# A change to a kernel

A Trainium2 kernel in Tile. Each change is traced through the code before it is run; then its result is given, and at the end why.

## The inputs

From the reference program:

~~~python
D_MODEL = 1024
BATCH = 1
SEQ = 512
DEPTH = 2
N_A = DEPTH // 2
N_B = DEPTH - N_A
MEM_LEN = 256
MEM_HEADS = 4
MEM_DH = D_MODEL // (2 * MEM_HEADS)
MEM_WIDTH = MEM_HEADS * MEM_DH
GLA_HEADS = 4
GLA_DV = D_MODEL // (2 * GLA_HEADS)
GLA_DK = GLA_DV // 2
GLA_QK = GLA_HEADS * GLA_DK
GLA_V = GLA_HEADS * GLA_DV
GLA_RANK = 16
GLA_TAU = 16.0
GLA_CHUNK = 64
NSA_HEADS = 8
NSA_GROUPS = 2
NSA_HPG = NSA_HEADS // NSA_GROUPS
NSA_DH = D_MODEL // (2 * NSA_HEADS)
NSA_WIDTH = NSA_HEADS * NSA_DH
KV_WIDTH = NSA_GROUPS * NSA_DH
CMP_BLOCK = 32
CMP_STRIDE = 16
CMP_HIDDEN = 256
SEL_BLOCK = 64
SEL_TOPN = 16
WINDOW = 512
Q_BLOCK = 128
FFN_DIM = ((8 * D_MODEL // 3 + 127) // 128) * 128
CONV_WIDTH = 3
EPS = 1e-6
A_PROJ = 2 * GLA_QK + 2 * GLA_V + GLA_RANK + MEM_WIDTH
B_PROJ = NSA_WIDTH + 3 * NSA_HEADS + MEM_WIDTH
SHARED_KV_PROJ = 6 * KV_WIDTH
F32 = jnp.float32
DEPTH_2 = 1
D_MIX = D_MODEL
SC_WIDTH = D_MIX // 4
SC_GROUPS = 4
SC_KERNEL = 3
GDN_WIDTH = D_MIX // 2
def setup_inputs(seed=0):
    out = dict(first_inputs(seed))
    for name, value in second_inputs(seed + 1).items():
        if name != "x":
            out[name + "_2"] = value
    return out
def setup_inputs(seed=0):
    import zlib
    import numpy as np
    out = dict(_drawn_inputs(seed))
    spreads = {}
    factors = {'g_mem': 8.0,
     'conv_b': 6.011,
     'a_b_alpha': 8.0,
     'a_g_head': 4.194,
     'g_kv': 8.0,
     'pe_k': 8.0,
     'w_norm_mix_2': 2.681,
     'w_gdn_norm_2': 28.567,
     'w_norm_ffn_2': 12.223,
     'w_norm_final_2': 7.743,
     'g_ffn': 3.217,
     'pe_v': 8.0}
    for name, (base, spread) in spreads.items():
        noise = np.random.default_rng([zlib.crc32(name.encode()), seed]).standard_normal(out[name].shape)
        drawn = base * np.exp(spread * noise) if base else spread * noise
        out[name] = __import__('jax').numpy.asarray(drawn.astype(out[name].dtype))
    for name, factor in factors.items():
        out[name] = (out[name] * factor).astype(out[name].dtype)
    return out
~~~

## The kernel

This version passes the check below. Parts that the changes do not touch are left out, as marked.

~~~python
import math
from contextlib import contextmanager
import numpy as np
import concourse.bacc as bacc
import concourse.bass as bass
import concourse.tile as tile
from concourse import mybir
from concourse.bass_utils import run_bass_kernel_spmd
F32 = mybir.dt.float32
F32R = mybir.dt.float32r
AF = mybir.ActivationFunctionType
ALU = mybir.AluOpType
AX = mybir.AxisListType
PSUM = bass.MemoryType.PSUM
P = 128
T = 512
D = 1024
KC = 8
FF = 2816
NJ = FF // P
EPS = 1e-6
CHUNKS = ((0, 6), (6, 12), (12, 17), (17, 22))
NEG = -1.0e30
def unit_list():
    u = []
    full = tuple(range(KC))
    def f(key, src, l, cols):
        u.append((key, src, l, full, cols, P))
    def t(key, src, l, cols):
        u.append((key + (0,), src, l, (0, 1, 2, 3), cols, len(cols)))
        u.append((key + (1,), src, l, (4, 5, 6, 7), cols, len(cols)))
# ... lines 32 to 83 left out
def unit_map():
    m, off = {}, 0
    for key, src, l, kcs, cols, width in unit_list():
        m[key] = (off, len(kcs), width)
        off += P * len(kcs) * width
    return m, off
VEC = (("gmix", 16), ("gffn", 16), ("gmem", 16), ("gkv", 8), ("gfin", 8), ("wn2", 8), ("wf2", 8),
       ("wfin2", 8), ("cw", 132), ("cb", 44), ("fc2", 132), ("sconv", 6), ("gconv", 48),
       ("ghead", 1), ("gdnn", 1), ("pek", 16), ("pev", 16), ("alog", 16), ("dtb", 16))
CST = (("ident", 128), ("masks", 1024), ("tri", 128), ("strict", 128), ("nlow", 128),
       ("nones", 128), ("negm", 128))
CPH = (("mlev", 1152), ("alibi", 512), ("cdist", 128), ("qsc", 4))
SMALL = (("walpha", 256), ("wck2", 128), ("wcv2", 128))
def offsets(spec):
    m, o = {}, 0
    for n, w in spec:
        m[n] = (o, w)
        o += w
    return m, o
def constants():
# ... lines 104 to 106 left out
    masks = np.zeros((P, 8, P))
    mlev = np.zeros((P, 9, P))
    for l in range(7):
        h = 64 >> l
        blk, up = i // (2 * h), (i // h) % 2
        masks[:, l] = (blk[:, None] == blk[None, :]) & (up[:, None] == 0) & (up[None, :] == 1)
        mid = blk * 2 * h + h
        a = i[:, None]
        hi = (a >= mid[None, :]) & (a <= i[None, :]) & (up[None, :] == 1)
        lo = (a > i[None, :]) & (a < mid[None, :]) & (up[None, :] == 0)
        mlev[:, l] = (hi | lo) / 16.0
    masks[:, 7] = np.eye(P)
    mlev[:, 7] = (i[:, None] <= i[None, :]) / 16.0
    mlev[:, 8] = (i[:, None] > i[None, :]) / 16.0
    c["masks"], c["mlev"] = masks.reshape(P, -1), mlev.reshape(P, -1)
    c["tri"] = i[:, None] <= i[None, :]
    c["strict"] = i[:, None] < i[None, :]
# ... lines 124 to 134 left out
    c["qsc"] = 0.125 * 2.0 ** (np.arange(4)[None, :] + 4 * (i[:, None] >= 64) + 1.0)
    cat = lambda spec: np.concatenate([np.asarray(c[n], np.float32).reshape(P, w) for n, w in spec], axis=1)
    return cat(CST), cat(CPH)
def layout(inp):
# ... lines 139 to 142 left out
    wp = np.zeros(total, np.float32)
    for key, src, l, kcs, cols, width in unit_list():
        w = x[src] if l is None else x[src][l]
        off = m[key][0]
        v = wp[off:off + P * len(kcs) * width].reshape(P, len(kcs), width)
        v[:, :, :len(cols)] = w.reshape(-1, P, w.shape[-1])[list(kcs)][:, :, cols].transpose(1, 0, 2)
    col = lambda a: np.asarray(a, np.float32).reshape(-1, P).T
    rep = lambda a: np.broadcast_to(np.tile(np.asarray(a, np.float32).reshape(-1), 4)[None, :], (P, 16))
    pe = lambda a: a.reshape(16, P).T
    vec = {"gmix": col(x["g_mix"]), "gffn": col(x["g_ffn"]), "gmem": col(x["g_mem"]), "gkv": col(x["g_kv"]),
# ... lines 153 to 156 left out
           "pev": pe(x["pe_v"]), "alog": rep(x["gdn_a_log_2"]), "dtb": rep(x["gdn_dt_bias_2"])}
    vec = np.concatenate([vec[n].reshape(P, w) for n, w in VEC], axis=1)
    wal = np.zeros((P, 256), np.float32)
    wal[:16] = x["a_w_alpha"][0]
    wal[16] = x["a_b_alpha"][0]
    w2 = lambda a: a.reshape(2, P, 64).transpose(1, 0, 2).reshape(P, P)
    small = np.concatenate([wal, w2(x["w_ck2"]), w2(x["w_cv2"])], axis=1)
    ck = lambda a: a.reshape(4, 4, P, 256).transpose(0, 2, 1, 3).reshape(4, P, 1024)
    wc1 = np.stack([ck(x["w_ck1"]), ck(x["w_cv1"])])
# ... lines 166 to 169 left out
    return {k: np.ascontiguousarray(v, dtype=np.float32) for k, v in out.items()}
class Net:
    def __init__(self, tc, ins, out):
        self.tc, self.nc, self.ins, self.out = tc, tc.nc, ins, out
        nc = self.nc
        self.V, self.A, self.G, self.PE = nc.vector, nc.scalar, nc.gpsimd, nc.tensor
        self.umap = unit_map()[0]
        self.voff, self.nv = offsets(VEC)
        self.coff, self.ncst = offsets(CST)
        self.n = 0
        self.flip = 0
        pool = lambda name, bufs, **k: tc.tile_pool(name=name, bufs=bufs, **k)
        self.pools = (pool("keep", 1), pool("wpool", 3), pool("xr", 16), pool("tiny", 6))
        self.stag, self.ptag = "s", "aux"
    def __enter__(self):
        self.keep, self.wpool, self.xr, self.tiny = [p.__enter__() for p in self.pools]
        return self
    def __exit__(self, *a):
        for p in reversed(self.pools):
            p.__exit__(*a)
    @contextmanager
    def phase(self, name, sbuf, psum):
        self.sbufs, self.pbufs = sbuf, psum
        with self.tc.tile_pool(name=name + "_s", bufs=1, reuse_waits="tile") as self.scr, \
                self.tc.tile_pool(name=name + "_p", bufs=1, space=PSUM, reuse_waits="tile") as self.ps:
            yield
    @contextmanager
    def stream(self, stag, ptag):
        old = self.stag, self.ptag
        self.stag, self.ptag = stag, ptag
        yield
        self.stag, self.ptag = old
    def on(self, stag, ptag, gen):
        it = iter(gen)
        while True:
            with self.stream(stag, ptag):
                try:
                    next(it)
                except StopIteration as e:
                    return e.value
            yield
    def name(self, s):
        self.n += 1
        return f"{s}{self.n}"
    def s(self, shape=(P, T), tag=None, bufs=None):
        tag = tag or self.stag
        return self.scr.tile(list(shape), F32, tag=tag, name=self.name(tag), bufs=bufs or self.sbufs[tag])
    def r(self, shape=(P, T), tag=None, bufs=None):
        return self.s(shape, tag, bufs).bitcast(F32R)
    def xsplit(self, src, gain):
        h = self.xr.tile([P, T], F32R, tag="xr", name=self.name("xh"))
        l = self.xr.tile([P, T], F32R, tag="xr", name=self.name("xl"))
        return self.split(src, gain, pair=(h, l))
    def t(self, shape, tag="t", bufs=None):
        tag = self.stag + tag
        return self.tiny.tile(list(shape), F32, tag=tag, name=self.name(tag), bufs=bufs)
    def p(self, shape=(P, T), tag=None):
        tag = tag or self.ptag
        return self.ps.tile(list(shape), F32, tag=tag, name=self.name(tag), bufs=self.pbufs[tag])
    def mm(self):
        return self.p(tag="mm")
    def v(self, name, i=0, n=1):
        o = self.voff[name][0] + i
        return self.vec[:, o:o + n]
    def c(self, name):
        o, w = self.coff[name]
        return self.cst[:, o:o + w]
    def phase_const(self, name):
        o, w = offsets(CPH)[0][name]
        t = self.s((P, w), "c_" + name, 1)
        self.nc.sync.dma_start(out=t, in_=self.ins["cph"][:, o:o + w])
        return t
    def setup(self):
        nc, sync = self.nc, self.nc.sync
        self.x = [self.keep.tile([P, T], F32, name=f"x{k}") for k in range(KC)]
        self.vec = self.keep.tile([P, self.nv], F32, name="vec")
        self.small = self.keep.tile([P, 512], F32, name="small")
        self.cst = self.keep.tile([P, self.ncst], F32, name="cst")
        sync.dma_start(out=self.vec, in_=self.ins["vec"])
        for k in range(KC):
            (sync if k % 2 else nc.scalar).dma_start(out=self.x[k], in_=self.ins["xT"][k])
        self.A.dma_start(out=self.cst, in_=self.ins["cst"])
        self.A.dma_start(out=self.small, in_=self.ins["small"])
        self.ident = self.c("ident")
        self.masks = self.c("masks").rearrange("p (l t) -> p l t", l=8)
        self.ones = self.keep.tile([P, 1], F32, name="ones")
        self.G.memset(self.ones, 1.0)
    def weights(self, *key):
        off, nk, width = self.umap[key]
        n = nk * width
        raw = self.wpool.tile([P, 1024], F32, tag="raw", name=self.name("raw"), bufs=4)
        hi = self.wpool.tile([P, 1024], F32R, tag="whi", name=self.name("whi"), bufs=3)
        lo = self.wpool.tile([P, 1024], F32R, tag="wlo", name=self.name("wlo"), bufs=3)
        self.nc.sync.dma_start(out=raw[:, :n], in_=self.ins["wp"][off:off + P * n].rearrange("(p n) -> p n", p=P))
        self.A.activation(out=hi[:, :n], in_=raw[:, :n], func=AF.Copy)
        self.V.tensor_tensor(out=lo[:, :n], in0=raw[:, :n], in1=hi[:, :n].bitcast(F32), op=ALU.subtract)
        view = lambda t: t[:, :n].rearrange("p (k w) -> p k w", k=nk)
        return view(hi), view(lo)
    def acc3(self, out, wh, wl, xh, xl, first, last):
        mm = self.PE.matmul
        mm(out=out, lhsT=wh, rhs=xh, start=first, stop=False)
        mm(out=out, lhsT=wh, rhs=xl, start=False, stop=False)
        mm(out=out, lhsT=wl, rhs=xh, start=False, stop=last)
    def proj(self, key, xs, n=T):
        wh, wl = self.weights(*key)
        ps = self.mm()
        nk = wh.shape[1]
        for k in range(nk):
            self.acc3(ps[:, :n], wh[:, k], wl[:, k], xs[k][0], xs[k][1], k == 0, k == nk - 1)
        return ps
    def proj_tok(self, key, xs, nt):
        ps = [self.p((P, 2, 256), tag="mm") for _ in range(nt // 2)]
# ... lines 282 to 295 left out
    def split(self, src, gain=None, n=T, lo_eng=None, pair=None):
        h, l = pair or (self.r()[:, :n], self.r()[:, :n])
        if gain is None:
            self.A.activation(out=h, in_=src, func=AF.Copy)
            (lo_eng or self.V).tensor_tensor(out=l, in0=src, in1=h.bitcast(F32), op=ALU.subtract)
        else:
            self.A.activation(out=h, in_=src, func=AF.Copy, scale=gain)
            self.V.scalar_tensor_tensor(out=l, in0=src, scalar=gain, in1=h.bitcast(F32), op0=ALU.mult,
                                        op1=ALU.subtract)
        return h, l
    def table(self):
        self.tc.keep_in_program_order(self.nc.scalar.preload_act_table_set("natural_log_exp_and_others"))
    def sigmoid(self, out, src):
        self.A.activation(out=out, in_=src, func=AF.Abs)
        self.A.activation(out=out, in_=out, func=AF.Exp, scale=-1.0)
        self.A.activation(out=out, in_=out, func=AF.Ln, bias=1.0)
        self.V.scalar_tensor_tensor(out=out, in0=src, scalar=0.0, in1=out, op0=ALU.min, op1=ALU.subtract)
        self.A.activation(out=out, in_=out, func=AF.Exp)
    def silu(self, x, eng=None):
        g = self.s(x.shape)
        self.sigmoid(g, x)
        (eng or self.V).tensor_tensor(out=x, in0=x, in1=g, op=ALU.mult)
    def rsqrt(self, src, shape, scale, eps):
        v, y, w = self.t(shape, "rs_v"), self.t(shape, "rs_y"), self.t(shape, "rs_w")
        self.V.tensor_scalar(out=v, in0=src, scalar1=scale, scalar2=eps, op0=ALU.mult, op1=ALU.add)
        self.A.activation(out=w, in_=v, func=AF.Ln)
        self.A.activation(out=y, in_=w, func=AF.Exp, scale=-0.5)
        self.V.tensor_tensor(out=w, in0=y, in1=y, op=ALU.mult)
        self.V.tensor_tensor(out=w, in0=w, in1=v, op=ALU.mult)
        self.V.tensor_scalar(out=w, in0=w, scalar1=-0.5, scalar2=1.5, op0=ALU.mult, op1=ALU.add)
        o = self.t(shape, "rs_o", bufs=8)
        self.V.tensor_tensor(out=o, in0=y, in1=w, op=ALU.mult)
        return o
    def bcast(self, cols, ps=None):
        ps = self.p() if ps is None else ps
        for t, c in enumerate(cols):
            self.PE.transpose(ps[:, t * P:(t + 1) * P], c.to_broadcast([P, P]), self.ident)
        return ps
    def square_sum(self, tiles, scales=None, n=T, adds=None):
        acc = None
# ... lines 336 to 347 left out
    def col_sum(self, acc, n=T):
        ps = self.p()
        for t in range(n // P):
            self.PE.matmul(out=ps[:, t:t + 1], lhsT=acc[:, t * P:(t + 1) * P], rhs=self.ones, start=True, stop=True)
        return ps[:, :n // P]
    def rstd(self, acc, n=T):
        return self.rsqrt(self.col_sum(acc, n), [P, n // P], 1.0 / D, EPS)
    def spread(self, rs, n=T):
        ps = self.bcast([rs[:, t:t + 1] for t in range(n // P)])
        R = self.s()[:, :n]
        self.V.tensor_copy(R, ps[:, :n])
        return R
    def row_rstd(self, sqs, scale, eps):
        n = len(sqs)
        ps = self.p()
        for i, q in enumerate(sqs):
            for t in range(4):
                self.PE.matmul(out=ps[:, t * n + i:t * n + i + 1], lhsT=q[:, t * P:(t + 1) * P], rhs=self.ones,
                               start=True, stop=True)
        return self.rsqrt(ps[:, :4 * n], [P, 4 * n], scale, eps)
    def stack(self, src, g, n=T):
        a, b = slice(64 * g, 64 * g + 64), slice(64 - 64 * g, 128 - 64 * g)
        o = self.r()[:, :n]
        self.A.activation(out=o[a], in_=src[a], func=AF.Copy)
        self.V.tensor_tensor(out=o[b], in0=src[a], in1=o[a].bitcast(F32), op=ALU.subtract)
        return o
    def twice(self, src, g, h, l):
        a, b = slice(64 * g, 64 * g + 64), slice(64 - 64 * g, 128 - 64 * g)
        self.A.activation(out=h[a], in_=src[a], func=AF.Copy)
        self.V.tensor_tensor(out=l[a], in0=src[a], in1=h[a].bitcast(F32), op=ALU.subtract)
        self.A.activation(out=h[b], in_=src[a], func=AF.Copy)
        self.V.tensor_copy(l[b], l[a].bitcast(F32))
    def mem_kv(self, l):
        M = 256
        xs = []
        acc = None
# ... lines 384 to 402 left out
        if l == 0:
            self.G.tensor_tensor(out=acc[:, :M], in0=acc[:, :M], in1=acc[:, M:], op=ALU.add)
            self.mem_rs = self.keep.tile([P, 2], F32, name="mem_rs")
            self.V.tensor_copy(self.mem_rs, self.rstd(acc, M))
            self.mem_R = self.keep.tile([P, M], F32, name="mem_R")
# ... lines 408 to 423 left out
    def mem_head(self, h, q, mk, mv):
        M = 256
        kT = mk[h // 2][:, h % 2]
        pt = [self.s(), self.s()]
        for half in range(2):
            ps = self.p((P, 2, M))
            mx, sm = self.t([P, 2], "mx"), self.t([P, 2], "sm")
            for i in range(2):
                t = 2 * half + i
                self.PE.matmul(out=ps[:, i], lhsT=q[:, t * P:(t + 1) * P], rhs=kT, start=True, stop=True)
            self.V.tensor_reduce(out=mx, in_=ps, axis=AX.X, op=ALU.max, negate=True)
            e = self.s((P, 2, M))
            for i in range(2):
# ... lines 437 to 446 left out
            for m in range(2):
                self.V.tensor_copy(pt[m][:, half * M:(half + 1) * M], pp[:, m])
        po = self.p()
        for m in range(2):
            self.PE.matmul(out=po, lhsT=mv[m][:, h * P:(h + 1) * P], rhs=pt[m], start=m == 0, stop=m == 1)
        return self.split(po)
    def mem_attend(self, l, name, xs, R):
        mk, mv = yield from self.mem_kv(l)
        out = []
        for h in range(4):
            ps = self.proj((name, h), xs)
            q = self.s()
            self.V.scalar_tensor_tensor(out=q, in0=ps, scalar=P ** -0.5, in1=R, op0=ALU.mult, op1=ALU.mult)
            yield
            out.append(self.mem_head(h, q, mk, mv))
            yield
        return out
    def gla(self, xs, R, rs):
        V, A, G, PE = self.V, self.A, self.G, self.PE
        ident = self.ident
        ps = self.proj(("galr",), xs)
        alr = self.s()[:32]
        G.memset(alr, 1.0)
        V.tensor_tensor(out=alr[:16], in0=ps[:16], in1=R[:16], op=ALU.mult)
        q, k = [], []
        for i in range(2):
            ps = self.proj(("gq", i), xs)
            q.append(self.s())
            V.scalar_tensor_tensor(out=q[i], in0=ps, scalar=0.125, in1=R, op0=ALU.mult, op1=ALU.mult)
            ps = self.proj(("gk", i), xs)
            k.append(self.s())
            V.tensor_tensor(out=k[i], in0=ps, in1=R, op=ALU.mult)
        la = []
        wal = self.small[:17, 0:256]
        for half in range(2):
# ... lines 482 to 490 left out
            h, lo = self.r((P, 2, 256)), self.r((P, 2, 256))
            A.activation(out=h, in_=e, func=AF.Copy)
            V.tensor_tensor(out=lo, in0=e, in1=h.bitcast(F32), op=ALU.subtract)
            la += [(h[:, i], lo[:, i]) for i in range(2)]
        ml = self.s((P, 9, P), "E").rearrange("p l t -> p (l t)")
        o, w = offsets(CPH)[0]["mlev"]
        self.nc.sync.dma_start(out=ml, in_=self.ins["cph"][:, o:o + w])
        mlev = self.scr.tile([P, 1152], F32R, tag="mlev", name="mlev", bufs=1)
        V.tensor_copy(mlev, ml)
        v = [self.s() for _ in range(4)]
        for i in range(2):
            pss = self.proj_tok(("gv", i), xs, 4)
            for t in range(4):
                A.activation(out=v[t][:, i * 256:(i + 1) * 256], in_=pss[t // 2][:, t % 2], func=AF.Copy,
                             scale=rs[:, t:t + 1])
        yield
        outs, rss = [], []
        for p in range(2):
            S = None
            po = [self.p(tag="acc") for _ in range(2)]
            for t in range(4):
                tok = slice(t * P, (t + 1) * P)
                E = self.s((P, 9, P), "E")
                el = self.t([P, 1], "el")
                for g in range(3):
                    ps = self.p((P, 3, P))
                    rhs = mlev[:, g * 384:(g + 1) * 384]
                    sl = slice(p * P, (p + 1) * P)
                    PE.matmul(out=ps, lhsT=la[t][0][:, sl], rhs=rhs, start=True, stop=False)
                    PE.matmul(out=ps, lhsT=la[t][1][:, sl], rhs=rhs, start=False, stop=True)
                    A.activation(out=E[:, 3 * g:3 * g + 3], in_=ps, func=AF.Exp)
                V.tensor_copy(el, E[:, 7, P - 1:])
                for l in range(7):
                    h = 64 >> l
                    f = lambda ap: ap.rearrange("p (b u h) -> p b u h", u=2, h=h)
                    e = f(E[:, l])
                    V.tensor_tensor(out=e[:, :, 1], in0=e[:, :, 1], in1=f(q[p][:, tok])[:, :, 1], op=ALU.mult)
                    G.tensor_tensor(out=e[:, :, 0], in0=e[:, :, 0], in1=f(k[p][:, tok])[:, :, 0], op=ALU.mult)
                V.tensor_tensor(out=E[:, 7], in0=E[:, 7], in1=q[p][:, tok], op=ALU.mult)
                V.tensor_tensor(out=E[:, 8], in0=E[:, 8], in1=k[p][:, tok], op=ALU.mult)
                for hh in range(2):
                    rows = slice(64 * hh, 64 * hh + 64)
                    hd = 2 * p + hh
                    am = self.s((P, 8, P), "am")
                    for g in range(2):
                        ps = self.p((P, 4, P))
                        for l in range(4):
                            lv = 4 * g + l
                            a, b = (E[rows, lv],) * 2 if lv < 7 else (k[p][rows, tok], q[p][rows, tok])
                            PE.matmul(out=ps[:, l], lhsT=a, rhs=b, start=True, stop=True)
                        V.tensor_tensor(out=am[:, 4 * g:4 * g + 4], in0=ps, in1=self.masks[:, 4 * g:4 * g + 4],
                                        op=ALU.mult)
                    G.tensor_tensor(out=am[:, 0:4], in0=am[:, 0:4], in1=am[:, 4:8], op=ALU.add)
                    G.tensor_tensor(out=am[:, 0:2], in0=am[:, 0:2], in1=am[:, 2:4], op=ALU.add)
                    G.tensor_tensor(out=am[:, 0], in0=am[:, 0], in1=am[:, 1], op=ALU.add)
                    o = po[hh][:, tok]
                    PE.matmul(out=o, lhsT=v[t][:, hd * P:(hd + 1) * P], rhs=am[:, 0], start=True, stop=S is None)
                    if S is not None:
                        PE.matmul(out=o, lhsT=S[rows], rhs=E[rows, 7], start=False, stop=True)
                if t == 3:
                    break
                pk = self.p((P, P))
                PE.transpose(pk, E[:, 8], ident)
                kt = self.s((P, P), "kt", 2)
                A.activation(out=kt, in_=pk, func=AF.Copy)
                pS = self.p((P, P))
                for hh in range(2):
                    rows = slice(64 * hh, 64 * hh + 64)
                    hd = 2 * p + hh
                    PE.matmul(out=pS[rows], lhsT=kt[:, rows], rhs=v[t][:, hd * P:(hd + 1) * P], start=True, stop=True)
                Sn = self.s((P, P), "S", 3)
                if S is None:
                    V.tensor_copy(Sn, pS)
                else:
                    V.scalar_tensor_tensor(out=Sn, in0=S, scalar=el, in1=pS, op0=ALU.mult, op1=ALU.add)
                S = Sn
                yield
            sqs = []
            for hh in range(2):
                o, sq = self.s(), self.s()
                A.activation(out=sq, in_=po[hh], func=AF.Square)
                V.tensor_copy(o, po[hh])
                outs.append(o)
                sqs.append(sq)
            rss.append(self.row_rstd(sqs, 1.0 / P, EPS))
            yield
        return outs, rss
    def gated_norm(self, outs, cols, gain, gates):
        cat = []
        for h in range(4):
            pb = self.bcast(cols[h])
            o = outs[h]
            self.V.scalar_tensor_tensor(out=o, in0=o, scalar=gain, in1=pb, op0=ALU.mult, op1=ALU.mult)
            self.V.tensor_tensor(out=o, in0=o, in1=gates[h], op=ALU.mult)
            cat.append(self.split(o, lo_eng=self.G))
        return cat
    def silu_gates(self, name, xs, R):
        out = []
        for i in range(4):
            ps = self.proj((name, i), xs)
            z = self.s()
            self.V.tensor_tensor(out=z, in0=ps, in1=R, op=ALU.mult)
            self.silu(z, self.G)
            out.append(z)
            yield
        return out
    def fill_a(self, xs, R):
        m = yield from self.mem_attend(0, "amq", xs, R)
        yield from self.add_proj("ao", 0, m)
        return (yield from self.silu_gates("gr", xs, R))
    def fill_b(self, xs, R):
        m = yield from self.mem_attend(1, "bmq", xs, R)
        yield from self.add_proj("bo", 0, m)
    def merge(self, *gens, rates=None):
        out, live = [None] * len(gens), list(range(len(gens)))
        while live:
            for i in list(live):
                for _ in range(rates[i] if rates else 1):
                    try:
                        next(gens[i])
                    except StopIteration as e:
                        out[i] = e.value
                        live.remove(i)
                        break
        return out
    def add_proj(self, name, part, cat, done=None):
        for u in range(4):
            wh, wl = self.weights(name, part, u)
            for i in range(2):
                o = 2 * u + i
                ps = self.mm()
                c = slice(i * P, (i + 1) * P)
                for k in range(4):
                    self.acc3(ps, wh[:, k, c], wl[:, k, c], cat[k][0], cat[k][1], k == 0, k == 3)
                self.V.tensor_tensor(out=self.x[o], in0=self.x[o], in1=ps, op=ALU.add)
                if done is not None:
                    done(o)
            yield
    def conv(self, src, taps, width, bias=None, out=None):
        V = self.V
        o = self.s() if out is None else out
        if bias is None:
            V.tensor_scalar(out=o, in0=src[:, 0:T], scalar1=taps(0), scalar2=None, op0=ALU.mult)
        else:
            V.tensor_scalar(out=o, in0=src[:, 0:T], scalar1=taps(0), scalar2=bias, op0=ALU.mult, op1=ALU.add)
        for j in range(1, width):
            V.scalar_tensor_tensor(out=o, in0=src[:, j:j + T], scalar=taps(j), in1=o, op0=ALU.mult, op1=ALU.add)
        return o
    def padded(self, ps, R, width):
        w = width - 1
        t = self.s((P, 520), "pad")
        self.G.memset(t[:, 0:w], 0.0)
        self.V.tensor_tensor(out=t[:, w:w + T], in0=ps, in1=R, op=ALU.mult)
        return t[:, :w + T]
    def ffn(self, b, xs, R, done):
        V, A, G = self.V, self.A, self.G
        def pair(j):
            pa = self.proj(("up", b, j, 0), xs)
            pad = self.padded(pa, R, 3)
            if b < 2:
                c = self.conv(pad, lambda i: self.v("cw", (3 * b + i) * NJ + j), 3, self.v("cb", b * NJ + j))
            else:
                c = self.conv(pad, lambda i: self.v("fc2", 2 * NJ * i + j), 3)
            A.activation(out=c, in_=c, func=AF.Silu)
            pb = self.proj(("up", b, j, 1), xs)
            if b < 2:
                G.tensor_tensor(out=c, in0=c, in1=R, op=ALU.mult)
                V.tensor_tensor(out=c, in0=pb, in1=c, op=ALU.mult)
            else:
                pad = self.padded(pb, R, 3)
                w = self.conv(pad, lambda i: self.v("fc2", 2 * NJ * i + NJ + j), 3)
                G.tensor_tensor(out=c, in0=c, in1=w, op=ALU.mult)
            return self.split(c, lo_eng=self.G)
        def down(ci, gs):
            for o in range(KC):
                ps = self.proj(("dn", b, ci, o), gs)
                V.tensor_tensor(out=self.x[o], in0=self.x[o], in1=ps, op=ALU.add)
                if ci == len(CHUNKS) - 1:
                    done(o)
        held = None
        for ci, (j0, j1) in enumerate(CHUNKS):
            gs = [pair(j0)]
            if held is not None:
                down(*held)
            gs += [pair(j) for j in range(j0 + 1, j1)]
            held = (ci, gs)
        down(*held)
    def feeder(self, gains, square=True, sq_scale=None):
        st = {"xs": [[] for _ in gains], "acc": None}
        def done(o):
            for i, g in enumerate(gains):
                st["xs"][i].append(self.xsplit(self.x[o], g(o)))
            if not square:
                return
            sq = self.s()
            if sq_scale is None:
                self.A.activation(out=sq, in_=self.x[o], func=AF.Square)
            else:
                self.A.activation(out=sq, in_=self.x[o], func=AF.Square, scale=sq_scale(o))
            if st["acc"] is None:
                st["acc"] = sq
            else:
                self.G.tensor_tensor(out=st["acc"], in0=st["acc"], in1=sq, op=ALU.add)
        return st, done
    def compress(self, kv):
        V, A, PE = self.V, self.A, self.PE
        flat = []
        for src, pe in zip(kv, ("pek", "pev")):
            F = [self.s((P, 8, 64)) for _ in range(2)]
# ... lines 700 to 710 left out
        for u in range(4):
            w = []
            for i in range(2):
                w.append(self.wpool.tile([P, 4, 256], F32, tag="raw", name=self.name("raw"), bufs=4))
# ... lines 715 to 720 left out
        hT = []
# ... lines 722 to 739 left out
    def nsa(self, xs, R, rs):
        V, A, G, PE = self.V, self.A, self.G, self.PE
# ... lines 742 to 762 left out
        VSW = self.s((P, 4, 256), "VSW")
# ... lines 764 to 781 left out
        VC = self.s((64, 64), "VC", 1)
        V.tensor_copy(VC, pv)
        yield
        ps = self.proj(("gl",), xs)
        glr = self.s()
        V.tensor_tensor(out=glr[:24], in0=ps[:24], in1=R[:24], op=ALU.mult)
# ... lines 788 to 790 left out
        gates = self.s((P, 4, 8, 3), "gates", 1)
# ... lines 792 to 794 left out
        def scores(j, Q, qt):
# ... lines 796 to 834 left out
            return ec, es
        def values(qt, ec, es, po):
            tok = slice(qt * P, qt * P + P)
            pt = self.p((64, P), "tp")
# ... lines 839 to 860 left out
        for j in range(4):
# ... lines 862 to 864 left out
            Q = [self.stack(t, hh) for hh in range(2)]
# ... lines 866 to 893 left out
    def stick(self, xs, R, rs):
        V, A, G, PE = self.V, self.A, self.G, self.PE
        low = self.keep.tile([P, 2, P], F32R, name="low")
# ... lines 897 to 955 left out
    def gdn_gates(self, xs, R):
        V, A, PE = self.V, self.A, self.PE
        ps = self.proj(("gab",), xs)
        row = self.s()
        V.tensor_tensor(out=row[:8], in0=ps[:8], in1=R[:8], op=ALU.mult)
# ... lines 961 to 963 left out
        k = lambda n: self.keep.tile([P, 16], F32, name=n)
        f = lambda ap: ap.rearrange("p (c h) -> p c h", c=4)
        x, g, e, beta = k("g_x"), k("g_g"), k("g_e"), k("g_beta")
        V.tensor_tensor(out=f(x), in0=pt[:, :, 0:4], in1=f(self.v("dtb", 0, 16)), op=ALU.add)
        A.activation(out=e, in_=x, func=AF.Abs)
        A.activation(out=e, in_=e, func=AF.Exp, scale=-1.0)
        A.activation(out=e, in_=e, func=AF.Ln, bias=1.0)
        V.scalar_tensor_tensor(out=x, in0=x, scalar=0.0, in1=e, op0=ALU.max, op1=ALU.add)
        A.activation(out=g, in_=self.v("alog", 0, 16), func=AF.Exp)
        V.scalar_tensor_tensor(out=g, in0=x, scalar=-1.0, in1=g, op0=ALU.mult, op1=ALU.mult)
# ... lines 974 to 977 left out
        PE.matmul(out=pc[:, 0], lhsT=self.c("tri"), rhs=g, start=True, stop=True)
        PE.matmul(out=pc[:, 1], lhsT=self.c("nones"), rhs=g, start=True, stop=True)
        Gc, nG, eG, tot, tail = k("g_c"), k("g_n"), k("g_eg"), k("g_tot"), k("g_tail")
        V.tensor_copy(Gc, pc[:, 0])
        V.tensor_scalar(out=nG, in0=pc[:, 0], scalar1=-1.0, scalar2=None, op0=ALU.mult)
        V.scalar_tensor_tensor(out=tail, in0=pc[:, 1], scalar=-1.0, in1=nG, op0=ALU.mult, op1=ALU.add)
        A.activation(out=tail, in_=tail, func=AF.Exp)
        A.activation(out=tot, in_=pc[:, 1], func=AF.Exp, scale=-1.0)
        A.activation(out=eG, in_=Gc, func=AF.Exp)
        V.tensor_tensor(out=eG, in0=eG, in1=beta, op=ALU.mult)
        return Gc, nG, eG, tot, tail, beta
    def gdn_head(self, h, xs, R, gt):
        V, A, G, PE = self.V, self.A, self.G, self.PE
# ... lines 991 to 1003 left out
        sq = []
# ... lines 1005 to 1008 left out
        rs = self.row_rstd(sq, 1.0, EPS)
        yield
        pb = self.bcast([rs[:, 2 * t:2 * t + 1] for t in range(4)])
        V.scalar_tensor_tensor(out=q, in0=q, scalar=P ** -0.5, in1=pb, op0=ALU.mult, op1=ALU.mult)
        pb = self.bcast([rs[:, 2 * t + 1:2 * t + 2] for t in range(4)])
        V.tensor_tensor(out=k, in0=k, in1=pb, op=ALU.mult)
        pb = self.bcast([col(beta, c) for c in range(4)])
        kb = self.s()
        V.tensor_tensor(out=kb, in0=k, in1=pb, op=ALU.mult)
        pg = self.bcast([col(Gc, c) for c in range(4)])
        DT, eg = self.s(), self.s()
        A.activation(out=eg, in_=pg, func=AF.Exp)
# ... lines 1021 to 1024 left out
        A.activation(out=DT, in_=DT, func=AF.Exp)
        yield
        hf = lambda: [self.s((P, 256), "h") for _ in range(2)]
        U, AT = hf(), self.s()
        ps = self.p()
# ... lines 1030 to 1036 left out
        two = lambda f: [f(slice(c * P, c * P + P)) for c in range(2)]
        W = hf()
# ... lines 1039 to 1042 left out
        tok = []
# ... lines 1044 to 1063 left out
        kt, vt = tok
        Wb, wT = hf(), hf()
        row = lambda a, i: a[:, h::4][:, 2 * i:2 * i + 2].unsqueeze(2).to_broadcast([P, 2, P])
        for i in range(2):
            V.tensor_tensor(out=c2(Wb[i]), in0=c2(W[i]), in1=row(beta, i), op=ALU.mult)
            G.tensor_tensor(out=c2(W[i]), in0=c2(W[i]), in1=row(beG, i), op=ALU.mult)
            pw = self.p((P, 256))
            two(lambda s: PE.matmul(out=pw[:, s], lhsT=kt[:, 256 * i + s.start:256 * i + s.stop], rhs=W[i][:, s],
                                    start=True, stop=True))
            A.activation(out=wT[i], in_=pw, func=AF.Copy, scale=-1.0)
        yield
        S = None
        po = self.p(tag="acc")
        for c in range(4):
            s = slice(c * P, c * P + P)
            s2 = slice(c % 2 * P, c % 2 * P + P)
            pn = self.p((P, P))
            PE.matmul(out=pn, lhsT=Wb[c // 2][:, s2], rhs=vt[:, s], start=True, stop=S is None)
            if S is not None:
                PE.matmul(out=pn, lhsT=wT[c // 2][:, s2], rhs=S, start=False, stop=True)
            vn = self.s((P, P), "vn")
            V.tensor_copy(vn, pn)
            if c < 3:
                vs = self.s((P, P), "vn")
                A.activation(out=vs, in_=pn, func=AF.Copy, scale=col(tail, c))
            yield
            if c < 3:
                pS = self.p((P, P))
                PE.matmul(out=pS, lhsT=kt[:, s], rhs=vs, start=True, stop=True)
                Sn = self.s((P, P), "S")
                if S is None:
                    V.tensor_copy(Sn, pS)
                else:
                    V.scalar_tensor_tensor(out=Sn, in0=S, scalar=col(tot, c), in1=pS, op0=ALU.mult, op1=ALU.add)
            PE.matmul(out=po[:, s], lhsT=vn, rhs=AT[:, s], start=True, stop=S is None)
            if S is not None:
                PE.matmul(out=po[:, s], lhsT=S, rhs=eg[:, s], start=False, stop=True)
            S = Sn
            yield
        o, sq = self.s(), self.s()
        A.activation(out=sq, in_=po, func=AF.Square)
        V.tensor_copy(o, po)
        rs = self.row_rstd([sq], 1.0 / P, EPS)
        return o, [rs[:, t:t + 1] for t in range(4)]
    def gdn_rest(self, k, v, q, eg, DT, AT, out):
        four = lambda f: [f(slice(c * P, c * P + P)) for c in range(4)]
        ps = self.p()
        four(lambda sl: self.PE.matmul(out=ps[:, sl], lhsT=k[:, sl], rhs=q[:, sl], start=True, stop=True))
        self.V.tensor_tensor(out=AT, in0=ps, in1=DT, op=ALU.mult)
        self.G.tensor_tensor(out=eg, in0=eg, in1=q, op=ALU.mult)
        yield
        for a in (k, v):
            ps = self.p()
            four(lambda sl: self.PE.transpose(ps[:, sl], a[:, sl], self.ident))
            out.append(self.s())
            self.A.activation(out=out[-1], in_=ps, func=AF.Copy)
            yield
    def heads(self, xs, R, gt, lag):
# ... lines 1122 to 1130 left out
                        live.discard(h)
            tick += 1
            yield
        return out
    def fill_c(self, xs, R, rs):
        a = yield from self.stick(xs, R, rs)
        b = yield from self.short_conv(xs, R)
        yield from self.add_proj("mo", 0, b + a)
        return (yield from self.silu_gates("dz", xs, R))
    def run(self):
        V = self.V
        seq = lambda g: self.merge(g)[0]
        with self.phase("a", {"s": 22, "f": 15, "E": 3, "am": 2}, {"mm": 3, "aux": 3, "acc": 2}):
            self.setup()
            self.table()
            st, done = self.feeder([lambda o: self.v("gmix", o)])
            for o in range(KC):
                done(o)
            xs = st["xs"][0]
            rs = self.rstd(st["acc"])
            R = self.spread(rs)
            (outs, rss), gates = self.merge(self.gla(xs, R, rs), self.on("f", "mm", self.fill_a(xs, R)), rates=(1, 3))
            cols = [[rss[h // 2][:, 2 * t + h % 2:2 * t + h % 2 + 1] for t in range(4)] for h in range(4)]
            cat = self.gated_norm(outs, cols, self.v("ghead"), gates)
            st, done = self.feeder([lambda o: self.v("gffn", o)])
            seq(self.add_proj("ao", 1, cat, done))
            rs = self.rstd(st["acc"])
        ffn = {"s": 44, "pad": 4}, {"mm": 6, "aux": 2}
        with self.phase("af", *ffn):
            R = self.spread(rs)
            xs = st["xs"][0]
            st, done = self.feeder([lambda o: self.v("gmix", 8 + o)])
            self.ffn(0, xs, R, done)
            self.table()
            rs = self.rstd(st["acc"])
        with self.phase("b", {"s": 29, "f": 13, "KS": 4, "VSW": 1, "hT": 3},
                        {"mm": 2, "S": 2, "tp": 2, "acc": 1, "aux": 1}):
            R = self.spread(rs)
            xs = st["xs"][0]
            ocat, _ = self.merge(self.nsa(xs, R, rs), self.on("f", "mm", self.fill_b(xs, R)), rates=(1, 1))
            st, done = self.feeder([lambda o: self.v("gffn", 8 + o)])
            seq(self.add_proj("bo", 1, ocat, done))
            rs = self.rstd(st["acc"])
        with self.phase("bf", *ffn):
            R = self.spread(rs)
            gw = self.t([P, 8], "gw", 1)
            V.tensor_tensor(out=gw, in0=self.v("gfin", 0, 8), in1=self.v("wn2", 0, 8), op=ALU.mult)
            xs = st["xs"][0]
            st, done0 = self.feeder([lambda o: gw[:, o:o + 1]])
            st2, done1 = self.feeder([], sq_scale=lambda o: self.v("gfin", o))
            def both(o):
                done0(o)
                done1(o)
# ... lines 1184 to 1189 left out
            V.tensor_tensor(out=t1, in0=t1, in1=ss, op=ALU.mult)
            r2 = self.rsqrt(t1, [P, 4], 1.0 / D, EPS)
            V.tensor_tensor(out=t2, in0=r1, in1=r2, op=ALU.mult)
        sb = {"s": 16, "f": 11, "pad": 3, "sv": 4, "vn": 4, "S": 2, "h": 16}
        for j in range(4):
            sb.update({f"e{j}": 1, f"z{j}": 1, f"m{j}": 2})
        with self.phase("c", sb, {"mm": 3, "aux": 3, "acc": 1, "sacc": 1}):
            R1 = self.spread(r1)
            R = self.spread(t2)
# ... lines 1199 to 1202 left out
            gt = self.gdn_gates(xs, R)
            heads, gates = self.merge(self.heads(xs, R, gt, (0, 10, 20, 30)),
                                      self.on("f", "mm", self.fill_c(xs, R, t2)), rates=(1, 1))
            gcat = self.gated_norm([a[0] for a in heads], [a[1] for a in heads], self.v("gdnn"), gates)
            st, done = self.feeder([lambda o: self.v("wf2", o)])
            seq(self.add_proj("mo", 1, gcat, done))
            rs = self.rstd(st["acc"])
        with self.phase("cf", *ffn):
            R = self.spread(rs)
# ... lines 1212 to 1215 left out
            R = self.spread(self.rstd(st["acc"]))
# ... lines 1217 to 1221 left out
def body(tc, ins, out):
    with Net(tc, ins, out) as net:
        net.run()
def kernel(**inputs):
    arrays = layout(inputs)
    nc = bacc.Bacc("TRN2", target_bir_lowering=False, num_devices=1)
    ins = {n: nc.dram_tensor(n, a.shape, mybir.dt.from_np(a.dtype), kind="ExternalInput").ap()
           for n, a in arrays.items()}
    out = nc.dram_tensor("yT", (KC, P, T), F32, kind="ExternalOutput").ap()
    with tile.TileContext(nc) as tc:
        body(tc, ins, out)
    r = run_bass_kernel_spmd(nc, [arrays], core_ids=[0])
    return np.ascontiguousarray(np.asarray(r.results[0]["yT"]).reshape(D, T).T)[None]
~~~

## The check

Each version is built for the chip and then run in the instruction-level simulator with its race detector on. The run must end, and the outputs must be finite and agree with the reference within bounds. A version can fail by a data race, a semaphore race, a deadlock, NaN or inf, wrong values, a read of memory that it has not written, or a refusal by the build. The simulator fills memory that was never written with NaN and refuses most reads of bytes that still belong to an earlier tile. Tile gives a tile its slot at its first write; tiles of one tag take their slots in the order in which the code first writes them, while other ready work may be reordered; a deadlock over slots is found when the kernel is built. The race detector takes semaphore waits and drains, with what follows from them, as order. Queue order serves between TensorE's matmuls and transposes, except in the row-tile case below; on another engine it does not order a compute instruction's write after an earlier compute instruction's read, whatever the distance. It also counts as data races, when nothing orders them, two engines on one PSUM bank and 32-partition quadrant, reads included; two matmuls from different row tiles of one tiling mode into one bank and quadrant; and two Pool instructions in which different Q7 cores both read or both write the same 16 partitions, the cores being counted from each operand's start partition. A wait on an engine's compute instruction covers its earlier compute instructions. Most reads of SBUF or PSUM bytes last written under another tensor's name are refused, padding included.

## Change 1, to the kernel above

~~~diff
--- before.py
+++ after.py
@@ -179,7 +179,7 @@
         self.n = 0
         self.flip = 0
         pool = lambda name, bufs, **k: tc.tile_pool(name=name, bufs=bufs, **k)
-        self.pools = (pool("keep", 1), pool("wpool", 3), pool("xr", 16), pool("tiny", 6))
+        self.pools = (pool("keep", 1), pool("wpool", 3), pool("xr", 16), pool("tiny", 4))
         self.stag, self.ptag = "s", "aux"
     def __enter__(self):
         self.keep, self.wpool, self.xr, self.tiny = [p.__enter__() for p in self.pools]
@@ -504,12 +504,13 @@
                 A.activation(out=v[t][:, i * 256:(i + 1) * 256], in_=pss[t // 2][:, t % 2], func=AF.Copy,
                              scale=rs[:, t:t + 1])
         yield
-        outs, rss = [], []
-        for p in range(2):
-            S = None
-            po = [self.p(tag="acc") for _ in range(2)]
-            for t in range(4):
-                tok = slice(t * P, (t + 1) * P)
+        S = [None, None]
+        out = self.s((P, 4, T), "go")
+        for t in range(4):
+            tok = slice(t * P, (t + 1) * P)
+            po = self.p((P, 4, P), "acc")
+            Es, els = [], []
+            for p in range(2):
                 E = self.s((P, 9, P), "E")
                 el = self.t([P, 1], "el")
                 for g in range(3):
@@ -528,53 +529,52 @@
                     G.tensor_tensor(out=e[:, :, 0], in0=e[:, :, 0], in1=f(k[p][:, tok])[:, :, 0], op=ALU.mult)
                 V.tensor_tensor(out=E[:, 7], in0=E[:, 7], in1=q[p][:, tok], op=ALU.mult)
                 V.tensor_tensor(out=E[:, 8], in0=E[:, 8], in1=k[p][:, tok], op=ALU.mult)
-                for hh in range(2):
-                    rows = slice(64 * hh, 64 * hh + 64)
-                    hd = 2 * p + hh
-                    am = self.s((P, 8, P), "am")
-                    for g in range(2):
-                        ps = self.p((P, 4, P))
-                        for l in range(4):
-                            lv = 4 * g + l
-                            a, b = (E[rows, lv],) * 2 if lv < 7 else (k[p][rows, tok], q[p][rows, tok])
-                            PE.matmul(out=ps[:, l], lhsT=a, rhs=b, start=True, stop=True)
-                        V.tensor_tensor(out=am[:, 4 * g:4 * g + 4], in0=ps, in1=self.masks[:, 4 * g:4 * g + 4],
-                                        op=ALU.mult)
-                    G.tensor_tensor(out=am[:, 0:4], in0=am[:, 0:4], in1=am[:, 4:8], op=ALU.add)
-                    G.tensor_tensor(out=am[:, 0:2], in0=am[:, 0:2], in1=am[:, 2:4], op=ALU.add)
-                    G.tensor_tensor(out=am[:, 0], in0=am[:, 0], in1=am[:, 1], op=ALU.add)
-                    o = po[hh][:, tok]
-                    PE.matmul(out=o, lhsT=v[t][:, hd * P:(hd + 1) * P], rhs=am[:, 0], start=True, stop=S is None)
-                    if S is not None:
-                        PE.matmul(out=o, lhsT=S[rows], rhs=E[rows, 7], start=False, stop=True)
-                if t == 3:
-                    break
+                Es.append(E)
+                els.append(el)
+                yield
+            for hd in range(4):
+                p, hh = divmod(hd, 2)
+                E = Es[p]
+                rows = slice(64 * hh, 64 * hh + 64)
+                am = self.s((P, 8, P), "am")
+                for g in range(2):
+                    ps = self.p((P, 4, P))
+                    for l in range(4):
+                        lv = 4 * g + l
+                        a, b = (E[rows, lv],) * 2 if lv < 7 else (k[p][rows, tok], q[p][rows, tok])
+                        PE.matmul(out=ps[:, l], lhsT=a, rhs=b, start=True, stop=True)
+                    V.tensor_tensor(out=am[:, 4 * g:4 * g + 4], in0=ps, in1=self.masks[:, 4 * g:4 * g + 4], op=ALU.mult)
+                at = self.s((P, P), "at")
+                V.tensor_reduce(out=at, in_=am.rearrange("p l t -> p t l"), axis=AX.X, op=ALU.add)
+                o = po[:, hd]
+                PE.matmul(out=o, lhsT=v[t][:, hd * P:(hd + 1) * P], rhs=at, start=True, stop=t == 0)
+                if t:
+                    PE.matmul(out=o, lhsT=S[p][rows], rhs=E[rows, 7], start=False, stop=True)
+                if hh == 0 or t == 3:
+                    continue
                 pk = self.p((P, P))
                 PE.transpose(pk, E[:, 8], ident)
-                kt = self.s((P, P), "kt", 2)
+                kt = self.s((P, P), "kt")
                 A.activation(out=kt, in_=pk, func=AF.Copy)
                 pS = self.p((P, P))
-                for hh in range(2):
-                    rows = slice(64 * hh, 64 * hh + 64)
-                    hd = 2 * p + hh
-                    PE.matmul(out=pS[rows], lhsT=kt[:, rows], rhs=v[t][:, hd * P:(hd + 1) * P], start=True, stop=True)
-                Sn = self.s((P, P), "S", 3)
-                if S is None:
+                for i in range(2):
+                    PE.matmul(out=pS[64 * i:64 * i + 64], lhsT=kt[:, 64 * i:64 * i + 64],
+                              rhs=v[t][:, (2 * p + i) * P:(2 * p + i + 1) * P], start=True, stop=True)
+                Sn = self.s((P, P), "S")
+                if t == 0:
                     V.tensor_copy(Sn, pS)
                 else:
-                    V.scalar_tensor_tensor(out=Sn, in0=S, scalar=el, in1=pS, op0=ALU.mult, op1=ALU.add)
-                S = Sn
+                    V.scalar_tensor_tensor(out=Sn, in0=S[p], scalar=els[p], in1=pS, op0=ALU.mult, op1=ALU.add)
+                S[p] = Sn
                 yield
-            sqs = []
-            for hh in range(2):
-                o, sq = self.s(), self.s()
-                A.activation(out=sq, in_=po[hh], func=AF.Square)
-                V.tensor_copy(o, po[hh])
-                outs.append(o)
-                sqs.append(sq)
-            rss.append(self.row_rstd(sqs, 1.0 / P, EPS))
-            yield
-        return outs, rss
+            A.activation(out=out[:, :, tok], in_=po, func=AF.Copy)
+        sqs = []
+        for h in range(4):
+            sq = self.s()
+            A.activation(out=sq, in_=out[:, h], func=AF.Square)
+            sqs.append(sq)
+        rs = self.row_rstd(sqs, 1.0 / P, EPS)
+        return [out[:, h] for h in range(4)], [[rs[:, 4 * t + h:4 * t + h + 1] for t in range(4)] for h in range(4)]
     def gated_norm(self, outs, cols, gain, gates):
         cat = []
         for h in range(4):
@@ -1140,7 +1140,7 @@
     def run(self):
         V = self.V
         seq = lambda g: self.merge(g)[0]
-        with self.phase("a", {"s": 22, "f": 15, "E": 3, "am": 2}, {"mm": 3, "aux": 3, "acc": 2}):
+        with self.phase("a", {"s": 18, "f": 14, "E": 3, "am": 2, "go": 1, "at": 2, "kt": 2, "S": 4}, {"mm": 3, "aux": 3, "acc": 2}):
             self.setup()
             self.table()
             st, done = self.feeder([lambda o: self.v("gmix", o)])
@@ -1149,8 +1149,7 @@
             xs = st["xs"][0]
             rs = self.rstd(st["acc"])
             R = self.spread(rs)
-            (outs, rss), gates = self.merge(self.gla(xs, R, rs), self.on("f", "mm", self.fill_a(xs, R)), rates=(1, 3))
-            cols = [[rss[h // 2][:, 2 * t + h % 2:2 * t + h % 2 + 1] for t in range(4)] for h in range(4)]
+            (outs, cols), gates = self.merge(self.gla(xs, R, rs), self.on("f", "mm", self.fill_a(xs, R)), rates=(1, 2))
             cat = self.gated_norm(outs, cols, self.v("ghead"), gates)
             st, done = self.feeder([lambda o: self.v("gffn", o)])
             seq(self.add_proj("ao", 1, cat, done))
@@ -1163,11 +1162,11 @@
             self.ffn(0, xs, R, done)
             self.table()
             rs = self.rstd(st["acc"])
-        with self.phase("b", {"s": 29, "f": 13, "KS": 4, "VSW": 1, "hT": 3},
+        with self.phase("b", {"s": 28, "f": 13, "KS": 4, "VSW": 1, "hT": 3},
                         {"mm": 2, "S": 2, "tp": 2, "acc": 1, "aux": 1}):
             R = self.spread(rs)
             xs = st["xs"][0]
-            ocat, _ = self.merge(self.nsa(xs, R, rs), self.on("f", "mm", self.fill_b(xs, R)), rates=(1, 1))
+            ocat, _ = self.merge(self.nsa(xs, R, rs), self.on("f", "mm", self.fill_b(xs, R)), rates=(2, 3))
             st, done = self.feeder([lambda o: self.v("gffn", 8 + o)])
             seq(self.add_proj("bo", 1, ocat, done))
             rs = self.rstd(st["acc"])
~~~

### Trace

1. Hunks in order.
- `tiny` pool default bufs 6 to 4: tags `srs_v`, `srs_y`, `srs_w`, `sel`, `fmx`, `fsm` and others; `rs_o` keeps `bufs=8`.
- `gla` loop: t outer, p inner; new SBUF tile `out` (tag `go`, [128,4,512]); `po` becomes one PSUM tile [128,4,128] of tag `acc` per t; `S`, `Es`, `els` per p.
- `gla` head loop: four heads into `po[:, hd]`; three GpSimd adds replaced by `V.tensor_reduce` into `at`; state update at `hh == 1`; `po` evacuated by ScalarE into `out`; one `row_rstd` with n = 4.
- Phase a: `s` 22 to 18, `f` 15 to 14, new `go` 1, `at` 2, `kt` 2, `S` 4; rates (1,2); `cols` returned by `gla`.
- Phase b: `s` 29 to 28; rates (2,3).

2. The new `po`. `self.p((P, 4, P), "acc")` is 4 × 128 × 4 B = 2048 B per partition, one bank. Head hd writes columns hd·128 to hd·128+127 on all 128 partitions. Before the change `po[hh]` was a separate tile per hh, so hh = 0 and hh = 1 never shared a bank. Now all four heads share one.

3. Do the written-bits break? For t ≥ 1 the order on TensorE is: hd0 `start=True`, hd0 `start=False`, hd1 `start=True`, hd1 `start=False`, and so on. Each group is complete before the next `start=True` clears the bank's bits, and data stay. The values of closed groups are kept, so accumulation is sound.

4. Row tiles writing that bank. `PE.matmul(out=o, lhsT=v[t][:, hd * P:(hd + 1) * P], rhs=at, ...)` contracts over 128 partitions, the full array. `PE.matmul(out=o, lhsT=S[p][rows], rhs=E[rows, 7], start=False, stop=True)` contracts over 64 partitions with `rows = slice(64 * hh, 64 * hh + 64)`. By the Trainium skill, "TensorE: Matmul & The Clock Gate", the row tile position follows the operands' start partition: row tile 0 for hh = 0, row tile 64 for hh = 1. The Trainium skill, "PSUM — Partial Sum Buffer", states that different row tiles of one tiling mode may not write one bank and quadrant at once, and that software must synchronise them. At t = 0 `if t:` skips these matmuls, so no pair exists. At t = 1 call A0 the hd0 state matmul (row tile 0) and A1 the hd1 state matmul (row tile 64). Both land in the same bank on all four quadrants. Queue order does not count between them. Does a semaphore chain order A1 after A0?

5. TensorE order at t = 1, p = 0: hd0 scores g0, g1; hd0 v-matmul; A0; `if hh == 0 or t == 3: continue`; hd1 scores g0, g1 (`PE.matmul(out=ps[:, l], lhsT=a, rhs=b, ...)`); hd1 v-matmul; A1. The hd1 v-matmul reads `at`, so TensorE waits on VectorE's `tensor_reduce(out=at, ...)`. That reduce reads `am`, written by `V.tensor_tensor(out=am[:, 4 * g:4 * g + 4], in0=ps, ...)`, which waits on the hd1 score matmuls. Those follow A0 in code order, and a wait on an engine's compute instruction covers its earlier compute instructions. If the score matmuls of hd1 are queued behind A0, the chain A0, hd1 scores, VectorE, hd1 v-matmul, A1 is complete.

6. Is that queue position guaranteed? Ready work may be reordered. The hd1 scores need only `E`, `k`, `q` and an `aux` slot; they do not read `po` or `at`. A0 must follow the hd0 v-matmul, which waits for hd0's two mask products and a reduce of 1024 elements per partition on VectorE. `aux` has 3 slots: hd0 g0 and g1 take two, hd1 g0 can take the third at once, and hd1 g1 takes the slot freed by hd0's first mask product. `am` has 2 slots, one per head. So both hd1 score groups become ready before hd0's reduce ends, while the hd0 v-matmul is still blocked. TensorE then runs hd1 scores, hd0 v-matmul, A0, hd1 v-matmul, A1. The wait on hd1's `at` covers only matmuls queued before A0. `S[0]` and `E[rows, 7]` were ready long before. Nothing in the printed lines then waits on A0 before A1; only a full-array matmul stands between them, which gives queue order alone. Step 5's chain therefore does not hold in this schedule.

7. The other pairs. hd1 to hd2: `pk` and `pS` are written in code before hd2's `ps`, all tag `aux`, first written in code order. `pS` waits on `kt`, not on A1, so hd2's scores may also precede A1. hd2 to hd3 repeats step 6. The pairs recur at t = 1, 2, 3, and one unordered pair suffices.

8. Score matmuls in `aux`. Each `ps` tile takes one hh only; a slot passing from hh = 0 to hh = 1 is released through the VectorE read, a semaphore wait. `pS[64 * i:64 * i + 64]` are column tiles on disjoint quadrants with 128 contraction rows, which is allowed.

9. Slots. Tag `s` in phase a: `R`, q and k (4), v (4) stay live, 9; `alr` and the `la` tiles: the printed `h, lo` give 4 more, 13; `e` is written in lines left out. After the loop four `sq` bring at most 17, as q, k, v are then dead far fewer. `gated_norm` takes 8 for `cat` plus `R` and one `acc`, one `sq`. 18 suffices on the printed lines. `E`: 2 live per t of 3 slots, `ml` released after its copy. `S`: two old, two new, 4. `el`: 2 live of 4. `rsqrt` holds one each of v, y, w. `f` at 14 and phase b at 28 depend on `mem_kv`, `mem_head` and `nsa`, partly left out.

10. Space. Phase a: `s` −8 KiB, `f` −2 KiB, `go` +8 KiB, `at` +1 KiB, `S` +0.5 KiB, net −0.5 KiB. PSUM stays 3 + 3 + 2 = 8 banks.

11. Values and indices. `am.rearrange("p l t -> p t l")` with `AX.X` sums the 8 levels, all written by g = 0, 1. `S[p]` is replaced only after both heads read it. `out[:, :, tok]` is filled for t = 0..3 before the squares. `row_rstd` stores column `t * n + i` with n = 4, matching `4 * t + h`. `po` is read by ScalarE alone, after all four heads.

12. Weighing. The new fault is the sharing of one `po` bank by 64-row matmuls from row tiles 0 and 64, first at t = 1. It depends on the schedule, but step 6 shows the reordering is the natural one, and several pairs offer it. A slot deadlock from the smaller counts would come earlier, at build, yet no printed line shows one. The forecast is a PSUM data race between A0 and A1.

Verdict before the run: it fails with a data race (chance of passing: 30 in 100).

### Result

The version failed with a data race.

~~~text
PsumBankConflict: PSUM bank conflict (core 0): PE WRITE(acc203_1189) and the earlier PE WRITE(acc203_1189) both use PSUM bank 7, partitions 0-31, and nothing orders them: the earlier instruction is PE instruction #646 and engine PE is only synchronized with PE instructions through #643. PSUM collision: two Tensor Engine matmuls from different row tiles (stationary operands at SBUF partitions 0 and 64, tiling mode 64x128) write the same PSUM bank quadrant (partitions 0-127 and 0-127) without ordering. The PE array runs different row tiles of one tiling mode concurrently; on trn2 this is NRT error 1004 (PSUM_COLLISION) at 4 or more fp32 columns per matmul and silently wrong sums at 1-2 columns.
Prior Instruction I-1428 :  PE Matmult out=[dt.float32@acc203_1189_set:[[512, 128], [1, 128]]] in=[dt.float32@E204_1190_set+896:[[1152, 64], [1, 128]], dt.float32@S158_969_set:[[128, 64], [1, 128]]] start_tensor_calc=False stop_tensor_calc=True tile_size=(64, 128) tile_position=(0, 0) 
Current Instruction I-1445 :  PE Matmult out=[dt.float32@acc203_1189_set+128:[[512, 128], [1, 128]]] in=[dt.float32@E204_1190_set+74624:[[1152, 64], [1, 128]], dt.float32@S158_969_set+8192:[[128, 64], [1, 128]]] start_tensor_calc=False stop_tensor_calc=True tile_size=(64, 128) tile_position=(64, 0) 
~~~

## Trying a fix

Step 6 found this fault: I-1428 (output offset 0, position (0, 0)) is its A0 and I-1445 (output offset 128, position (64, 0)) its A1. Both write acc203_1189, bank 7; PE is synchronized only through #643, short of A0's #646.

~~~diff
--- before.py
+++ after.py
@@ -509,5 +509,5 @@
         for t in range(4):
             tok = slice(t * P, (t + 1) * P)
-            po = self.p((P, 4, P), "acc")
+            po = [self.p((P, 2, P), "acc") for _ in range(2)]
             Es, els = [], []
             for p in range(2):
@@ -547,5 +547,5 @@
                 at = self.s((P, P), "at")
                 V.tensor_reduce(out=at, in_=am.rearrange("p l t -> p t l"), axis=AX.X, op=ALU.add)
-                o = po[:, hd]
+                o = po[hh][:, p]
                 PE.matmul(out=o, lhsT=v[t][:, hd * P:(hd + 1) * P], rhs=at, start=True, stop=t == 0)
                 if t:
@@ -568,5 +568,6 @@
                 S[p] = Sn
                 yield
-            A.activation(out=out[:, :, tok], in_=po, func=AF.Copy)
+            for hh in range(2):
+                A.activation(out=out[:, hh::2, tok], in_=po[hh], func=AF.Copy)
         sqs = []
         for h in range(4):
~~~

Each `po[hh]` has its own bank and meets 64-row matmuls of one row tile only; slot reuse waits for the ScalarE copy. Slices `0::2` and `1::2` restore head order. Tag `acc` keeps 2 buffers, both now held within one t, so the next t waits for the copies, which need nothing later. The remaining risk is a second fault that the first hid, in left-out lines or phase b; it weighs little. Chance of passing: 86 in 100.

The patched version passed the check.

The run confirms that one bank per `hh` removes the reported conflict and that slots, slices and values hold; the patched version was not run on a chip. The patch cures the fault without added waits between the row tiles. It gives up the single `po` bank and the single copy; with both `acc` slots held in one t, the next t's first output must wait for one of this t's copies.

## Why change 1 failed

The rule stands in the message and in the Trainium skill, "PSUM — Partial Sum Buffer", which agree: matmuls from different row tiles of one tiling mode must not write one bank and quadrant unsynchronised. These write 128 fp32 columns each, so by that rule a chip would raise the collision error if they overlap (not run). Before the change, a separate `po[hh]` tile per `hh` protected the same matmul.

The trace in hindsight. Step 4 named the pair and the rule; step 6 decided it by showing that the chain of step 5 fails once the hd 1 scores are queued ahead of A0. The message confirms the pair and the missing wait. Through `at`, PE waits for the hd 1 scores before A1, yet it was synchronized only through #643, so those scores stood ahead of A0's #646; the rest of step 6's order is not printed. Step 9 rested on left-out lines for `e`, for `f` at 14 and for phase b at 28, and said so; the patched version passes with the same counts, so the slot doubt is settled. Whether the other pairs of step 7 also collide was not shown.

To carry over. When a change merges PSUM output tiles into one bank, list the start partition and row count of every matmul's stationary operand that writes it; matmuls from different row tiles of one tiling mode, here 64-row matmuls from partitions 0 and 64, need different banks, different quadrants of the bank, or a semaphore wait or an explicit drain between them that holds under reordering of ready work.
